# A change to a kernel

A Trainium2 kernel in raw Bass. Each change is traced through the code before it is run; then its result is given, and at the end why.

## The inputs

From the reference program:

~~~python
D_MODEL = 1024
BATCH = 1
SEQ = 256
DEPTH = 1
HEAD_DIM = 64
ROT_DIM = HEAD_DIM // 4
ROPE_THETA = 500000.0
NORM_EPS = 1e-6
NEG_INF = -1e30
BIG = 1e30
A_HEADS = 8
A_BLOCK = 256
A_TOPK = 3
A_QBLOCK = 64
B_HEADS = 8
B_KV_HEADS = 2
B_GROUP = B_HEADS // B_KV_HEADS
CMP_LEN = 32
CMP_STRIDE = 16
CMP_HIDDEN = 256
SLC_BLOCK = 64
SLC_TOPN = 16
WINDOW = 512
B_QBLOCK = 64
PEER_HEADS = 8
PEER_NKEYS = 128
PEER_N = PEER_NKEYS * PEER_NKEYS
PEER_QDIM = 256
PEER_HALF = PEER_QDIM // 2
PEER_TOPK = 16
PEER_CHUNK = 128
A_WIDTH = A_HEADS * HEAD_DIM
B_WIDTH = B_HEADS * HEAD_DIM
B_KV_WIDTH = B_KV_HEADS * HEAD_DIM
N_BRANCH = 2
IN_COLS = 3 * A_WIDTH + B_WIDTH + 6 * B_KV_WIDTH + 3 * B_HEADS + N_BRANCH * D_MODEL
DEPTH_2 = 2
N_MIXERS = 2
N_ATTN_LAYERS = (DEPTH_2 + 1) // 2
N_POOL_LAYERS = DEPTH_2 // 2
GRID_W = 64
EPS = 1e-6
N_HEADS = D_MODEL // HEAD_DIM
N_KV_HEADS = 4
GQA_GROUP = N_HEADS // N_KV_HEADS
Q_BLOCK = 128
ROPE_THETA_2 = 10000.0
ROPE_PAIRS = HEAD_DIM // 4
def setup_inputs(seed=0):
    out = dict(first_inputs(seed))
    for name, value in second_inputs(seed + 1).items():
        if name != "x":
            out[name + "_2"] = value
    return out
def setup_inputs(seed=0):
    import zlib
    import numpy as np
    out = dict(_drawn_inputs(seed))
    spreads = {}
    factors = {'b_merge': 2.994,
     'a_q_g': 4.592,
     'a_k_g': 3.921,
     'b_q_g': 3.898,
     'b_kc_g': 6.066,
     'b_ks_g': 5.519,
     'b_kw_g': 5.397,
     'cmp_pos_k': 4.72,
     'cmp_k_b1': 8.0,
     'cmp_k_b2': 8.0,
     'cmp_v_b1': 5.614,
     'cmp_v_b2': 3.386,
     'attn_norm_2': 4.946,
     'attn_q_gain_2': 8.0,
     'attn_k_gain_2': 7.574,
     'xattn_norm_2': 7.773,
     'mem_norm_2': 5.405,
     'ffn_conv_b_2': 3.004}
    for name, (base, spread) in spreads.items():
        noise = np.random.default_rng([zlib.crc32(name.encode()), seed]).standard_normal(out[name].shape)
        drawn = base * np.exp(spread * noise) if base else spread * noise
        out[name] = __import__('jax').numpy.asarray(drawn.astype(out[name].dtype))
    for name, factor in factors.items():
        out[name] = (out[name] * factor).astype(out[name].dtype)
    return out
~~~

## The kernel

This version passes the check below. Parts that the changes do not touch are left out, as marked.

~~~python
from contextlib import ExitStack
import numpy as np
import concourse.bass as bass
from concourse import mybir
F32 = mybir.dt.float32
F32R = mybir.dt.float32r
U32 = mybir.dt.uint32
BF16 = mybir.dt.bfloat16
ALU = mybir.AluOpType
ACT = mybir.ActivationFunctionType
AXX = mybir.AxisListType.X
P = 128
S = 256
T = S // P
D = 1024
KD = D // P
# ... lines 17 to 34 left out
D_FF = 2816
NF = D_FF // P
POOL_WINDOWS = (2, 4, 8, 16)
GRID_W = 64
UNIT_COLS = 1024
ROT = 16
RAW = 8
NSPLIT = 4
# ... lines 43 to 65 left out
UNITS = weight_units()
UNIT = {name: n for n, name in enumerate(UNITS)}
CHOICE = UNIT[("wq", 0)]
WIN_END = UNIT[("mg", 0)]
CMP0, CMP_END = UNIT[("cmp", 0, 0)], UNIT[("cmp", 1, 3)] + 1
UP0, UP2 = UNIT[("up", 0)], UNIT[("up", 2)]
FIRST2 = UNIT[("xk", 1, 0)]
PRELOAD = 48
ALONE, ALONE_END = FIRST2, len(UNITS)
# ... lines 75 to 84 left out
def bank_groups():
# ... lines 86 to 105 left out
    for i in range(DEPTH2):
        if i == 0:
            out += [(("qkt2", m), "a") for m in range(3)] + [(("xvb", 0), "x"), (("qkt2", 3), "a"), (("xvb", 1), "x"), (("qkt2", 4), "a")]
            for p in range(8):
                out += [(("y2", p), "d"), (("pt2", p), "t")]
        else:
            out += [(("pm", g), "d") for g in range(2)] + [(("xk", 1, 2), "a")] + [(("pm", g), "d") for g in range(2, 4)]
# ... lines 113 to 119 stand in the diff
RING = 4
def freed(q):
    who = GROUPS[q][1]
    return who, sum(1 for _, w in GROUPS[:q + 1] if w == who)
FILLED = {"attn": 0, "ffn0": 1, "x1": 3}
NORMS = ["norm1", "mem", "norm2", "attn", "x0", "ffn0", "pool", "x1", "ffn1", "final"]
TURNS = ["norm1", "norm2", "mem0", "mem1", "attn", "x0", "ffn0", "x1", "ffn1"]
GAINS_OF = TURNS + ["pool"]
BY_FACTORS = ("norm1", "norm2", "ffn1")
# ... lines 129 to 131 left out
SPREAD = ("norm2", "ffn1")
HT_BEGINS = {"x0": 16, "ffn0": 16, "x1": 16, "ffn1": 16}
# ... lines 134 to 136 left out
    def __init__(self, at=0):
        self.at = at
# ... lines 139 to 144 left out
CONV, BMERGE, PKEYS = SM.take(DEPTH2 * 2 * NF * 4), SM.take(2 * KD), SM.take(2 * NKEYS)
# ... lines 146 to 151 left out
def block_stack(nc: bass.Bass, x, mem, weights, expert_u, expert_v, small, layer1, band, wide_gains, out):
    with ExitStack() as ctx:
        def sb(name, shape, dt=F32):
            return ctx.enter_context(nc.sbuf_tensor(name, shape, dt))
        def sem(name):
            return ctx.enter_context(nc.semaphore(name))
# ... lines 158 to 166 left out
        wsplit = sb("wsplit", [P, NSPLIT, 2, UNIT_COLS], F32R)
# ... lines 168 to 175 left out
        def HT_at(name):
            at = HT_BEGINS.get(name, 0)
            return HT_room[:, at:at + 2 * KD * S].rearrange("p (b k s) -> p b k s", b=2, k=KD)
# ... lines 179 to 183 left out
        conv = smalls[:, CONV].rearrange("p (i f c) -> p i f c", i=DEPTH2, c=4)
# ... lines 185 to 187 left out
        def tensor(scope, name, *dims, dt=F32):
            return scope.enter_context(nc.sbuf_tensor(name, [P, *dims], dt))
# ... lines 190 to 196 left out
        def f32(ap):
            return ap.bitcast(F32)
# ... lines 199 to 207 left out
        inner = ExitStack()
# ... lines 209 to 221 left out
        c.at = 20 * S
        rtmp1 = area(attn1, c, 2, T, 8, ROT)
        c.at = 20 * S
# ... lines 225 to 229 left out
        c.at = 20 * S + 2048
# ... lines 231 to 244 left out
        inner = ExitStack()
# ... lines 246 to 309 left out
        X2 = tensor(second, "X2", T, D)
        H2 = tensor(second, "H2", T, D)
        inner = ExitStack()
# ... lines 313 to 320 left out
        inner = ExitStack()
        oT = tensor(inner, "oT", 2, KD, S, dt=F32R)
# ... lines 323 to 325 left out
        qkv = tensor(inner, "qkv", T, QKV)
        qkv_flat = qkv[:, :, :].rearrange("p t n -> p (t n)")
        qxT = qkv_flat[:, 0:KD * S].rearrange("p (k t) -> p k t", k=KD)
        qkT2 = tensor(inner, "qkT2", 12, S)
        rtmp2 = tensor(inner, "rtmp2", T, 4, 8, 2, 16)
        late = ExitStack()
        memk_lo = tensor(late, "memk_lo", KD, S, dt=F32R)
        late.close()
        probs2 = tensor(inner, "probs2", 3072)
        c = Columns()
        Pr2, PT2 = area(probs2, c, 4, T, S), area(probs2, c, 2, T, S)
        sq2 = probs2[:, 0:2 * T * 512].rearrange("p (b t n) -> p b t n", b=2, t=T)
        hstat2 = tensor(inner, "hstat2", 3, T, 20)
        inner.close()
# ... lines 340 to 345 stand in the diff
            heads = slice(8 * n, 8 * n + width // HD)
            return src[:, :, 512 * n:512 * n + width], sq[:, n % 2, :, 0:width], [st[:, w, :, heads] for w in range(3)]
        def head_block1(n):
            return head_block(n, NORMED, projq, sq1, hstat1)
# ... lines 350 to 352 left out
        def sb_raw(u):
            slot = u % RAW
            if u < FIRST2:
                return raw0[:, slot, :] if slot < 4 else raw1a[:, slot - 4, :]
            return raw1b[:, slot, :] if slot < 4 else raw0[:, slot - 4, :]
# ... lines 358 to 360 left out
        w_landed = [sem(f"w_landed{s}") for s in range(RAW)]
        w_hi, w_freed = sem("w_hi_made"), sem("w_freed")
        w_lo_up0 = sem("w_lo_of_first_up_by_pool")
        w_lo_out, w_lo_cmp = sem("w_lo_out_by_vector"), sem("w_lo_odd_of_compression_by_vector")
        w_lo_alone, ropeg_made = sem("w_lo_odd_by_vector"), sem("rope_gains_made")
# ... lines 366 to 376 left out
        bank_full = sem("bank_full")
        bank_freed = {"a": sem("bank_freed_by_scalar"), "d": sem("bank_freed_by_vector")}
# ... lines 379 to 396 left out
        hot_by_d, hot_by_p, hot_by_a = sem("hot_by_vector"), sem("hot_by_pool"), sem("hot_by_scalar")
        ones_made = sem("ones_made")
        hot_full, hot_out = sem("hot_full"), sem("hot_out")
        a_full, a_lo = sem("a_full"), sem("a_low_half_copied")
# ... lines 401 to 407 stand in the diff
        chain = sem("vector_chain")
        stored = [sem(f"stored{n}") for n in range(2 * T)]
        def bank(name):
            return PS[4 + GROUP[name] % RING]
        def wait_full(eng, name):
            eng.wait_ge(bank_full, sum(1 for n, _ in GROUPS[:GROUP[name] + 1] if n[0] not in ("ya", "yb", "y2", "pt2", "yx", "xvb", "held") and n != ("mg", 7)))
        def wait_freed(eng, name):
# ... lines 415 to 420 left out
                eng.wait_ge(t_out, JOBS["self"] + 2 * (name[1] + 1))
            else:
                eng.wait_ge(bank_freed[who], count)
        def wait_wide(eng, name):
# ... lines 425 to 431 stand in the diff
                return w_lo_out, (u - UP2) // 2 + 1
            if u == UP0:
                return w_lo_up0, 1
# ... lines 435 to 441 stand in the diff
            if CHOICE <= u < FIRST2:
                return w_lo_choice, (u - CHOICE) // 2 + 1
            return w_lo_even, u // 2 + 1 - (1 if u > UP0 else 0) - (0 if u < CHOICE else (FIRST2 - CHOICE) // 2)
        def wait_expert_slot(eng, u):
# ... lines 446 to 457 left out
        def wait_first_units_used(eng):
            for u in (CHOICE - 2, FIRST2 - 2, FIRST2 - 1):
                eng.wait_ge(*lo_made(u))
        def units_to(name):
            kind, at = name[0], name[1:]
            last = {
# ... lines 464 to 470 stand in the diff
        def units_of_turn(name):
            first = {"norm1": ("win", 0, 0), "norm2": ("wq", 0), "attn": ("qkv", 0, 0), "x": ("xq",), "ffn": ("ffu",)}
            key = first.get(name) or first.get(name[:-1])
            return UNIT[key if name in first else key + (int(name[-1]), 0)] + (2 if name in FILLED else 3) if key else 0
        def units_in_front_of_turn(name):
            return units_of_turn(name) - (1 if name in ("x0", "ffn1") else 0)
# ... lines 477 to 482 left out
        WO_SPLIT = UNIT["wo", 0] + 1
        def split_word(name):
            return (name[:-1], int(name[-1])) if name[-1].isdigit() else (name,)
        def tok(t):
            return slice(t * P, (t + 1) * P)
        def heads_v(at, h):
            return slice(at - NORMED + h * HD, at - NORMED + (h + 1) * HD)
# ... lines 490 to 508 left out
        def self_jobs():
            for p in range(8):
                for i in range(2):
                    kv = 2 * (p // 4) + i
                    vat = (N_HEADS + N_KV + kv) * HD
                    yield dict(
                        scale=hstat2[:, 2, :, 2 * p + i],
# ... lines 516 to 551 left out
        def win_parts(n, t):
            end = min(512 * (n + 1), PROJ)
            parts = []
# ... lines 555 to 564 left out
        def _(sp):
            def load(n, u):
                sp.dma_start(sb_raw(u), weights[n]).then_inc(w_landed[u % RAW], 16)
            def load_turns(n0, n1):
                with sp.Fori(n0 // RAW, n1 // RAW) as i:
                    for s in range(RAW):
                        made, count = lo_made(n0 + s - RAW)
                        sp.wait_ge(made, i * (RAW // 2) + (count - n0 // 2))
                        load(i * RAW + s, n0 + s)
            def load_units(u0, u1):
                for u in range(u0, u1):
                    sp.wait_ge(*lo_made(u - RAW))
                    load(u, u)
# ... lines 578 to 590 left out
            for e in range(BEFORE):
                sp.wait_ge(*lo_made(FIRST2 - RAW + e))
# ... lines 593 to 632 left out
            for i in range(PRELOAD, NKEYS // 2):
# ... lines 634 to 640 left out
                elif n < 6:
                    sp.dma_start(X2[:, n - 4, :], park[0][:, (n - 4) * D:(n - 3) * D]).then_inc(in_x2, 16)
# ... lines 643 to 651 left out
            n = FIRST2 + RAW
            sp.wait_ge(k_parked, 16)
            for t in range(T):
                sp.wait_ge(v_parked[t], 16)
            load_units(n, n + RAW)
            sp.dma_start(kv_in[:, :, :], park[1:3].rearrange("w p d -> p w d")).then_inc(in_kv, 16)
            load_units(n + RAW, n + 2 * RAW)
            sp.dma_start(wideg[:, :, :], wide_gains).then_inc(in_wide, 16)
# ... lines 660 to 668 stand in the diff
                sp.dma_start(out[0, tok(t), cols], H2[:, t, cols]).then_inc(stored[2 * t + h], 16)
            for done in stored:
                sp.wait_ge(done, 16)
        @block.tensor
        def _(pe):
            state = {"frees": 0}
            def mm(out, lhsT, rhs, start, stop, **kw):
                ins = pe.matmul(out, lhsT, rhs, start=start, stop=stop, **kw)
                if state["frees"]:
                    ins.then_inc(w_freed, 1)
                    state["frees"] = 0
                return ins
            def mm3(out, left, right, start, stop, **kw):
                for n, (a, b) in enumerate(((0, 0), (0, 1), (1, 0))):
                    ins = mm(out, left(a), right(b), start and n == 0, stop and n == 2, **kw)
                return ins
            def weights_of(*name):
                u = UNIT[name]
                pe.wait_ge(*lo_made(u))
                state["frees"] = u not in (0, FIRST2)
# ... lines 689 to 691 left out
            def open_bank(name):
                q = GROUP[name]
                if q >= RING:
                    wait_freed(pe, GROUPS[q - RING][0])
                return PS[4 + q % RING]
# ... lines 697 to 699 left out
            def turn_second_by_factors(name, H, X, b, fill):
                keep_busy(b, fill)
                for c in range(KD):
                    if c % 4 == 0:
                        pe.wait_ge(norm_h, 2 * T * NORMS.index(name) + c // 4 + 1)
                    pe.transpose(turned_chunk(name, c)[:, tok(0)], H[:, 0, c * P:(c + 1) * P], ident)
                pe.wait_ge(norm_h, 2 * T * (NORMS.index(name) + 1))
                for n in range(4):
                    for c in (n, n + 4):
                        ins = pe.matmul(turned_chunk(name, c)[:, tok(1)], X[:, 1, c * P:(c + 1) * P], diagonal, start=True, stop=True)
                    ins.then_inc(norm_t, 1)
# ... lines 711 to 741 left out
            def wait_turned(name, k):
                if name is not None:
                    pe.wait_ge(norm_d, KD * TURNS.index(name) + k + 1)
            def feature_tile(out, unit, src, fresh=None):
                w = tiles_of(weights_of(*unit), k=KD)
                for k in range(KD):
                    wait_turned(fresh, k)
                    ins = mm3(out, lambda a: w(a)[:, k, :], lambda b: src[:, b, k, :], k == 0, k == KD - 1)
                return ins
            def feature_groups(kind, units, groups, src, fresh=None):
                for g in groups:
                    b = open_bank(kind + (g,))
# ... lines 754 to 759 stand in the diff
                        pe.wait_ge(half_lo, q + 1)
                        w = lambda part: wsplit[:, q, part, :].rearrange("p (k n) -> p k n", k=2)
                    else:
                        w = tiles_of(weights_of("win", 0, q), k=2)
                    wait_turned(fresh, 2 * q + k)
                    for t in range(T):
                        mm3(banks[t][:, :], lambda a: src[:, a, 2 * q + k, tok(t)], lambda b: w(b)[:, k, :], q == k == 0, False)
            def token_major(kind, blocks, src, fresh, last_width=512):
                for n in range(blocks):
                    banks = [open_bank((kind, n, t)) for t in range(T)]
                    width = last_width if n == blocks - 1 else 512
                    for q in range(4):
                        if (kind, n) == ("win", 0) and q < IN_HALVES:
                            unit_by_halves(q, banks, src, fresh)
                            continue
                        w = tiles_of(weights_of(kind, n, q), k=2)
                        wait_turned(fresh if n == 0 else None, 2 * q + 1)
                        for t in range(T):
# ... lines 778 to 780 left out
                            if q == 3:
                                ins.then_inc(bank_full, 1)
# ... lines 783 to 808 left out
            def turn_heads(ms):
                for m in ms:
# ... lines 811 to 815 left out
                    ins.then_inc(bank_full, 1)
            def compressed_keys():
                b = open_bank(("kcT",))
                pe.wait_ge(cmp_key, 1)
                mm(b[:, 0:N_CMP], flat(kvc[0:N_CMP, 0, :, :]), ident[0:N_CMP, 0:N_CMP], True, True).then_inc(bank_full, 1)
            def compressed_scores():
# ... lines 822 to 829 left out
                ins.then_inc(bank_full, 1)
            def turn_compressed():
# ... lines 832 to 835 left out
                ins.then_inc(bank_full, 1)
# ... lines 837 to 1122 left out
            def early_step(e, k):
# ... lines 1124 to 1129 left out
                if k == KD - 1:
                    ins.then_inc(bank_full, 1)
# ... lines 1132 to 1136 left out
            for m in range(3):
# ... lines 1138 to 1141 left out
                ins.then_inc(bank_full, 1)
# ... lines 1143 to 1187 left out
            pe.sem_inc(a_v, BEGIN)
# ... lines 1189 to 1201 left out
            def mem_key(g, c):
# ... lines 1203 to 1209 left out
                if c == 1:
                    ins.then_inc(bank_full, 1)
# ... lines 1212 to 1217 left out
            for m in range(5):
# ... lines 1219 to 1226 left out
                ins.then_inc(bank_full, 1)
# ... lines 1228 to 1231 left out
            for i in range(DEPTH2):
                if i:
# ... lines 1234 to 1236 left out
                    for g in range(4):
# ... lines 1238 to 1244 left out
                        ins.then_inc(bank_full, 1)
                    def maps(t, g2, w):
# ... lines 1247 to 1253 left out
                        ins.then_inc(bank_full, 1)
# ... lines 1255 to 1260 left out
                if i:
                    turn_unscaled(X2, lambda h: pe.wait_ge(pool_done, T * (h + 1)))
                else:
                    turn_unscaled(X2, lambda h: pe.wait_ge(wide_out, 4 * WIDE.index("wo") + 3 + h))
                if i:
                    mem_key(3, 1)
                feature_groups(("xq", i), ("xq", i), range(3), HT_at(f"x{i}"), f"x{i}")
# ... lines 1268 to 1270 left out
                    pe.wait_ge(in_kv, 16)
                attention(f"x{i}", lambda: feature_groups(("xq", i), ("xq", i), [3], HT_at(f"x{i}")))
                wide(f"xo{i}", ("xo", i), oT, KD, lambda k: wait_freed(pe, ("yx", i, k // 2)))
                if i == 0:
# ... lines 1275 to 1286 stand in the diff
            def lo_turn(i, n0, slots):
                for s in slots:
                    pool.wait_ge(w_hi, i * RAW + (s + 1))
                    pool.tensor_tensor(wsplit[:, s % NSPLIT, 1, :], sb_raw(n0 + s), f32(wsplit[:, s % NSPLIT, 0, :]),
                                       ALU.subtract).then_inc(lo_made(n0 + s)[0], 1)
            odd = range(1, RAW, 2)
# ... lines 1293 to 1301 left out
            lo_turn(WIN_END // RAW, WIN_END, odd)
            with pool.Fori(CMP_END // RAW, UP0 // RAW) as i:
                lo_turn(i, CMP_END, odd)
            for u in range(UP0, UP2):
                pool.wait_ge(w_hi, u + 1)
                pool.tensor_tensor(wsplit[:, u % NSPLIT, 1, :], sb_raw(u), f32(wsplit[:, u % NSPLIT, 0, :]),
                                   ALU.subtract).then_inc(lo_made(u)[0], 1)
            with pool.Fori(CHOICE // RAW, FIRST2 // RAW) as i:
                lo_turn(i, CHOICE, range(RAW))
# ... lines 1311 to 1318 left out
            def u_second_part(s):
                pool.tensor_tensor(wsplit[:, s, 1, :], raw0[:, s, :], f32(wsplit[:, s, 0, :]), ALU.subtract).then_inc(u_lo, 1)
            pool.wait_ge(u_lo, 1)
            pool.wait_ge(u_hi, 2)
            u_second_part(1)
            with pool.Fori(1, (NKEYS - EARLY) // 2) as i:
# ... lines 1325 to 1330 stand in the diff
            def split_to(u1):
                for u in range(split[0], min(u1, limit[0])):
                    act.wait_ge(w_landed[u % RAW], 16 * (u // RAW + 1))
                    if FIRST2 <= u < FIRST2 + NSPLIT:
                        wait_expert_slot(act, u)
                    elif u >= NSPLIT:
                        act.wait_ge(w_freed, u - NSPLIT + 1)
                    if UNITS[u][0] == "pool":
                        act.wait_ge(pool_scaled, UNITS[u][1] + 1)
                    act.activation(wsplit[:, u % NSPLIT, 0, :], sb_raw(u), ACT.Copy).then_inc(w_hi, 1)
                    split[0] = u + 1
            def full(name):
                split_to(units_to(name) + 3)
                wait_full(act, name)
# ... lines 1345 to 1377 left out
            def norm_out(name, dst):
                i, n = TURNS.index(name), GAINS_OF.index(name)
                for c in range(KD):
# ... lines 1381 to 1384 left out
                    act.activation(dst[:, 0, c, :], turned_chunk(name, c), ACT.Copy, scale=gains[:, n, c:c + 1]).then_inc(norm_a, 1)
            def first_half_out(u):
                act.wait_ge(w_landed[u], 16)
                act.activation(wsplit[:, u, 0, 0:512], sb_raw(u)[:, 0:512], ACT.Copy).then_inc(half_hi, 1)
            def second_half_out(u):
                act.activation(wsplit[:, u, 0, 512:1024], sb_raw(u)[:, 512:1024], ACT.Copy).then_inc(w_hi, 1)
                split[0] = u + 1
            def first_norm_out():
                for c in range(KD):
# ... lines 1394 to 1400 left out
                    act.activation(HT[:, 0, c, :], first_chunk(c), ACT.Copy, scale=gains[:, 0, c:c + 1]).then_inc(norm_a, 1)
            def copy_bank(name, dst, width=512, rows=P, scale=1.0):
# ... lines 1403 to 1406 left out
                act.activation(dst, src, ACT.Copy, scale=scale).then_inc(bank_freed["a"], 1)
            def head_roots(k, group, hd, sq, st, ahead=0):
# ... lines 1409 to 1413 left out
                act.activation(st[1], st[0], ACT.Sqrt, bias=eps, scale=1.0 / HD).then_inc(head_root, 1)
            def attention(use, last_queries):
                _, _, Pb, Tb = USES[use]
                j0 = JOBS[use]
                def exponentials(h):
# ... lines 1419 to 1422 left out
                    for t in range(T):
                        ins = act.activation(Pb[:, j % 3, t, :], PS[h][:, t * S:(t + 1) * S], ACT.Exp, bias=att[:, 0, j % 4, t:t + 1],
                                             scale=stat[:, 4 + t:5 + t], accum_out=att[:, 1, j % 4, t:t + 1])
                    ins.then_inc(s_exp, 1)
                def turned_out(h):
# ... lines 1428 to 1431 left out
                    act.activation(flat(Tb[:, j % 2, :, :]), PS[h][:, :], ACT.Copy).then_inc(t_out, 1)
# ... lines 1433 to 1441 left out
            def attention_by_pairs(use):
# ... lines 1443 to 1445 left out
                for step in range(n + 2):
                    if (use, step) == ("ab", 0):
                        full(("qkt", 3))
                    if step < n:
                        for i in range(2):
# ... lines 1451 to 1454 left out
                            for t in range(T):
                                w = seen(use, t)
                                src = Sb[step % 2][:, i, t, 0:w] if Sb is not None else pair_bank(use, j)[:, t * S:(t + 1) * S]
                                scale = -1.0 if Sb is not None else jobs[2 * step + i]["scale"][:, t:t + 1]
                                ins = act.activation(Pb[:, j % 4, t, 0:w], src, ACT.Exp, bias=att[:, 0, j % 4, t:t + 1],
                                                     scale=scale, accum_out=att[:, 1, j % 4, t:t + 1])
# ... lines 1461 to 1468 left out
                    if 1 <= step <= n:
                        for i in range(2):
# ... lines 1471 to 1475 left out
                            act.activation(flat(Tb[:, j % slots, :, :])[:, 0:n_out], turned_bank(use, j)[:, 0:n_out],
                                           ACT.Copy).then_inc(t_out, 1)
# ... lines 1478 to 1532 left out
            def last_heads_out():
                full(("qkt", 6))
                for j in range(2):
                    ins = act.activation(qkT[:, 12 + j, :], bank(("qkt", 6))[:, j * S:(j + 1) * S], ACT.Copy,
                                         scale=hc1[:, 3 + j:4 + j])
# ... lines 1538 to 1541 left out
            for n in range(12, 16):
# ... lines 1543 to 1545 left out
                act.activation(mgate[:, n % KD, 1, :], src, ACT.Sigmoid,
                               bias=smalls[:, BMERGE][:, n:n + 1]).then_inc(last_gate_made, 1)
# ... lines 1548 to 1580 left out
            for t in range(T):
                for h in range(2):
                    wait_wide_done(act, "xv0", t, h)
                    act.activation(Hp[:, t, h * 512:(h + 1) * 512], PS[2 * t + h][:, :], ACT.Copy).then_inc(wide_out, 1)
# ... lines 1585 to 1589 left out
            act.activation(hT32_moved[:, :, :], hT32[:, :, :], ACT.Copy).then_inc(hT_moved, 1)
            def early_gelu(e):
                full(("ua", e))
                act.activation(early_a[:, e, :], bank(("ua", e))[:, 0:S], ACT.Gelu_apprx_tanh).then_inc(bank_freed["a"], 1)
# ... lines 1594 to 1614 left out
            for g in range(S // 4):
# ... lines 1616 to 1618 left out
                act.activation(gates[:, :, 4 * g:4 * g + 4], PS[g % 2][:, :].rearrange("p (i t) -> p i t", t=4),
                               ACT.Copy).then_inc(hot_out, 1)
# ... lines 1621 to 1625 left out
            def first_part(landed, turn, used, count, made, slot, src):
                act.wait_ge(landed, turn)
                act.wait_ge(used, count)
                act.activation(wsplit[:, slot, 0, :], src, ACT.Copy).then_inc(made, 1)
            def gelu(e, s):
                act.wait_ge(a_full, e + (1 - EARLY))
                act.wait_ge(a_w, e + (BEGIN - 1))
                act.activation(act_e[:, s, :], PS[s][:, S:2 * S], ACT.Copy).then_inc(a_lo, 1)
# ... lines 1634 to 1636 left out
            for e in range(2):
# ... lines 1638 to 1640 left out
                act.activation(wsplit[:, 2 + e, 0, :], v_raw(e), ACT.Copy).then_inc(v_hi, 1)
# ... lines 1642 to 1679 left out
            for t in range(T):
                wait_freed(act, ("xvb", t))
                act.dma_start(park[4][:, t * D:(t + 1) * D], H2[:, t, :]).then_inc(v_parked[t], 16)
# ... lines 1683 to 1685 left out
            for i in range(DEPTH2):
                if i:
                    norm_sums_by_halves("pool", X2, H2, after_wide("ffd0"))
                    split_to(UNIT["pool", 0] + 2)
                    for g in range(4):
# ... lines 1691 to 1693 left out
                        for c in range(2):
                            ct = 2 * g + c
                            ins = act.activation(oT[:, 0, ct, :], bank(("pm", g))[:, c * S:(c + 1) * S], ACT.Copy,
                                                 scale=gains[:, GAINS_OF.index("pool"), ct:ct + 1])
# ... lines 1698 to 1701 left out
                norm_out(f"x{i}", HT_at(f"x{i}"))
                split_to(units_of_turn(f"x{i}"))
                norm_sums(f"x{i}", X2, H2, (lambda t: act.wait_ge(pool_done, 2 * T)) if i else (lambda t: wait_wide(act, "wo")))
# ... lines 1705 to 1707 left out
                for g in range(3):
                    copy_bank(("xq", i, g), qxT[:, 2 * g:2 * g + 2, :], scale=X_HD ** -0.5)
# ... lines 1710 to 1714 left out
                    act.dma_start(f32(memk_lo[:, :, :]).rearrange("p k s -> p (k s)"), park[6]).then_inc(in_memk, 16)
                    act.dma_start(kv_in[:, 0, 0:512], park[3][:, 0:512]).then_inc(in_k1, 16)
                split_to(units_to(("xo", i)) + 2)
                norm_sums_by_halves(f"ffn{i}", X2, H2, after_wide(f"xo{i}"))
                split_to(units_of_turn(f"ffn{i}"))
# ... lines 1720 to 1743 stand in the diff
            act.wait_ge(final_inv, 1)
            act.activation(H2[:, 1, 0:512], with_gain[:, 1, :], ACT.Copy, scale=stat[:, 5:6]).then_inc(final_a, 1)
            act.wait_ge(final_a, 1)
            act.dma_start(out[0, tok(1), 0:512], H2[:, 1, 0:512]).then_inc(stored[2], 16)
        @block.vector
        def _(dve):
# ... lines 1750 to 1756 stand in the diff
                    split[0] = u + 1
            def full(name):
                split_to(units_to(name) + 3)
                wait_full(dve, name)
            def link(ins):
                ins.then_inc(chain, 1)
                links[0] += 1
                dve.wait_ge(chain, links[0])
            def parts(hi, lo, src):
                link(dve.tensor_copy(hi, src))
                return dve.tensor_tensor(lo, src, f32(hi), ALU.subtract)
            def row_scales(name):
                for t in range(T):
                    dve.wait_ge(norm_root, T * NORMS.index(name) + t + 1)
                    link(dve.reciprocal(stat[:, 4 + t:5 + t], stat[:, 2 + t:3 + t]))
                    dve.sem_inc(norm_h, 2)
# ... lines 1773 to 1782 left out
            def norm_out(name, dst):
                i, n = TURNS.index(name), GAINS_OF.index(name)
                for b in range(4):
                    split_to(units_in_front_of_turn(name))
                    for c in (2 * b, 2 * b + 1):
                        dve.wait_ge(norm_a, KD * i + (c + 1 if name in SPREAD else 2 * b + 2))
                        dve.scalar_tensor_tensor(out=dst[:, 1, c, :], in0=turned_chunk(name, c),
                                                 scalar=gains[:, n, c:c + 1], in1=f32(dst[:, 0, c, :]), op0=ALU.mult,
                                                 op1=ALU.subtract).then_inc(norm_d, 1)
                split_to(units_of_turn(name))
            def first_half_out(u):
                dve.wait_ge(half_hi, u + 1)
                dve.tensor_tensor(wsplit[:, u, 1, 0:512], sb_raw(u)[:, 0:512], f32(wsplit[:, u, 0, 0:512]),
                                  ALU.subtract).then_inc(half_lo, 1)
            def second_half_out(u):
                dve.wait_ge(w_hi, u + 1)
                dve.tensor_tensor(wsplit[:, u, 1, 512:1024], sb_raw(u)[:, 512:1024], f32(wsplit[:, u, 0, 512:1024]),
                                  ALU.subtract).then_inc(lo_made(u)[0], 1)
                split[0] = u + 1
            def first_norm_out():
                for c in range(KD):
# ... lines 1804 to 1808 left out
                    dve.scalar_tensor_tensor(out=HT[:, 1, c, :], in0=first_chunk(c), scalar=gains[:, 0, c:c + 1],
                                             in1=f32(HT[:, 0, c, :]), op0=ALU.mult, op1=ALU.subtract).then_inc(norm_d, 1)
            def copy_bank(name, dst, src):
                full(name)
                dve.tensor_copy(dst, src).then_inc(bank_freed["d"], 1)
            def wide_read(name, dst):
                if name == "ffd0":
                    split_to(units_to(split_word(name)))
                    dve.wait_ge(in_wide, 16)
                    for g in range(2):
                        u = UNIT["pool", g]
                        dve.wait_ge(w_landed[u % RAW], 16 * (u // RAW + 1))
                        w = sb_raw(u).rearrange("p (u c n) -> p u c n", u=2, c=2)
                        scale = wideg[:, 0, g * 512:(g + 1) * 512].rearrange("p (u n) -> p u n", u=2)
                        dve.tensor_tensor(w, w, scale.unsqueeze(2).to_broadcast([P, 2, 2, S]), ALU.mult).then_inc(pool_scaled, 1)
                split_to(units_to(split_word(name)) + 2)
                for t in range(T):
                    for h in range(2):
                        wait_wide_done(dve, name, t, h)
                        o = dst[:, t, h * 512:(h + 1) * 512]
                        dve.tensor_tensor(o, o, PS[2 * t + h][:, :], ALU.add).then_inc(wide_out, 1)
# ... lines 1830 to 1834 left out
            def head_norm(k, hd, sq, st, kinds, ahead):
# ... lines 1836 to 1838 left out
                dve.tensor_reduce(st[0], sq.rearrange("p t (h d) -> p t h d", d=HD), AXX, ALU.add).then_inc(head_sum, 1)
# ... lines 1840 to 1853 left out
                dve.tensor_tensor(hv[:, :, :, 8:16], by_cos[:, :, :, 8:16], by_sin[:, :, :, 0:8], ALU.add).then_inc(head_done, 1)
# ... lines 1855 to 1867 left out
            def head_sums(k, n, sq, st):
                dve.wait_ge(head_sq, k + 1)
                dve.tensor_reduce(st[0], sq.rearrange("p t (h d) -> p t h d", d=HD), AXX, ALU.add).then_inc(head_sum, 1)
            def query_block(n):
# ... lines 1872 to 1884 left out
                dve.sem_inc(head_done, 1)
# ... lines 1886 to 1899 left out
            def last_queries_out():
                full(("qkt", 3))
                dve.tensor_scalar(qkT[:, 6:8, :], bank(("qkt", 3))[:, :].rearrange("p (a b) -> p a b", a=2),
                                  qcol[:, 1:2], None, ALU.mult).then_inc(bank_freed["d"], 1)
# ... lines 1904 to 1963 left out
            def attention_by_pairs(use):
# ... lines 1965 to 1976 left out
                def scaled_maxima(p):
                    j, scale = j0 + 2 * p, hstat2[:, 2, :, 2 * p:2 * p + 2].rearrange("p t i -> p i t")
# ... lines 1979 to 2194 left out
            dve.tensor_tensor(tv[:, :, :, :], tv[:, :, :, :], gsum[:, 0, :, :].unsqueeze(3).to_broadcast([P, T, 8, TOPK]),
                              ALU.subtract).then_inc(gate_less, 1)
# ... lines 2197 to 2222 left out
            dve.sem_inc(a_w, BEGIN)
            def v_second_part(e, s):
                dve.wait_ge(v_hi, e + 1)
                src = v_raw(e) if isinstance(e, int) else raw0[:, 2 + s, :]
                dve.tensor_tensor(wsplit[:, 2 + s, 1, :], src, f32(wsplit[:, 2 + s, 0, :]),
                                  ALU.subtract).then_inc(v_lo, 1)
            def add_halves(e, s):
                dve.wait_ge(a_lo, e + (1 - EARLY))
                dve.tensor_tensor(act_e[:, s, :], PS[s][:, 0:S], act_e[:, s, :], ALU.add).then_inc(a_sum, 1)
            def weigh(e, s):
# ... lines 2233 to 2247 left out
                dve.tensor_tensor(wexp[:, s, 1, :], act_e[:, s, :], f32(wexp[:, s, 0, :]), ALU.subtract).then_inc(a_w, 1)
# ... lines 2249 to 2251 left out
            for e in range(1, EARLY):
                weigh(e, e % 2)
                if e == EARLY - 1:
                    dve.wait_ge(u_hi, 1)
                    dve.tensor_tensor(wsplit[:, 0, 1, :], raw0[:, 0, :], f32(wsplit[:, 0, 0, :]), ALU.subtract).then_inc(u_lo, 1)
# ... lines 2257 to 2278 left out
            for t in range(T):
                for h in range(2):
                    wait_wide_done(dve, "peer", t, h)
                    o = X2[:, t, h * 512:(h + 1) * 512]
                    dve.tensor_tensor(o, o, PS[4 + 2 * t + h][:, :], ALU.add).then_inc(wide_out, 1)
# ... lines 2284 to 2297 left out
            for i in range(DEPTH2):
                if i:
                    norm_scale("pool", X2, H2)
                    split_to(UNIT["pool", 0] + 2)
                    for g in range(4):
                        dve.wait_ge(pool_hi, g + 1)
                        for c in range(2):
                            ct = 2 * g + c
                            ins = dve.scalar_tensor_tensor(
                                out=oT[:, 1, ct, :], in0=bank(("pm", g))[:, c * S:(c + 1) * S],
                                scalar=gains[:, GAINS_OF.index("pool"), ct:ct + 1], in1=f32(oT[:, 0, ct, :]),
                                op0=ALU.mult, op1=ALU.subtract).then_inc(pool_lo, 1)
                        dve.wait_ge(pool_lo, 2 * g + 2)
                        dve.sem_inc(bank_freed["d"], 1)
                    for g2 in range(2):
                        for t in range(T):
                            full(("py", t, g2))
                            o = X2[:, t, g2 * 512:(g2 + 1) * 512]
                            dve.tensor_tensor(o, o, bank(("py", t, g2))[:, :], ALU.add).then_inc(pool_done, 1)
                            dve.wait_ge(pool_done, T * g2 + t + 1)
                            dve.sem_inc(bank_freed["d"], 1)
                norm_out(f"x{i}", HT_at(f"x{i}"))
                split_to(units_to(("xq", i, 2)) + 3)
                row_scales(f"x{i}")
                attention(f"x{i}", units_to(("xq", i, 3)) + 3)
# ... lines 2323 to 2351 stand in the diff
                inverse = dve.reciprocal(stat[:, 4 + t:5 + t], stat[:, 2 + t:3 + t])
                if t == 0:
                    link(inverse)
                    dve.wait_ge(final_gain, 1)
                    dve.tensor_scalar(H2[:, 0, 0:512], with_gain[:, 0, :], stat[:, 4:5], None, ALU.mult).then_inc(final_h, 1)
# ... lines 2357 to 2359 left out
                dve.scalar_tensor_tensor(out=H2[:, t, 512:1024], in0=X2[:, t, 512:1024], scalar=stat[:, 4 + t:5 + t],
# ... lines 2361 to 2369 left out
def rows(w, n, k):
    full = np.zeros((w.shape[0], n), np.float32)
# ... lines 2372 to 2375 left out
    at = np.cumsum([0, 512, 512, 512, 512, 128, 128, 128, 128, 128, 128, 24])
# ... lines 2377 to 2412 left out
def tables():
# ... lines 2414 to 2428 left out
    for g, w in enumerate(POOL_WINDOWS):
        for t in range(S):
            lo, hi = max(t - w // 2, 0), min(t + w - w // 2, S)
# ... lines 2432 to 2439 left out
def lay_out(a):
# ... lines 2441 to 2446 left out
    conv = np.stack([np.concatenate([a["ffn_conv_w_2"][i], a["ffn_conv_b_2"][i][None]]) for i in range(DEPTH2)])
    conv = conv.reshape(DEPTH2, 4, 2 * NF, P).transpose(3, 0, 2, 1).reshape(P, -1)
# ... lines 2449 to 2481 left out
~~~

## The check

Each version is built for the chip and then run in the instruction-level simulator with its race detector on. The run must end, and the outputs must be finite and agree with the reference within bounds. A version can fail by a data race, a semaphore race, a deadlock, NaN or inf, wrong values, a read of memory that it has not written, or a refusal by the build. The simulator fills memory that was never written with NaN and refuses most reads of bytes that still belong to an earlier tile. The race detector takes semaphore waits and drains, with what follows from them, as order. Queue order serves between TensorE's matmuls and transposes, except in the row-tile case below; on another engine it does not order a compute instruction's write after an earlier compute instruction's read, whatever the distance. It also counts as data races, when nothing orders them, two engines on one PSUM bank and 32-partition quadrant, reads included; two matmuls from different row tiles of one tiling mode into one bank and quadrant; and two Pool instructions in which different Q7 cores both read or both write the same 16 partitions, the cores being counted from each operand's start partition. A wait on an engine's compute instruction covers its earlier compute instructions. Most reads of SBUF or PSUM bytes last written under another tensor's name are refused, padding included.

## Change 1, to the kernel above

~~~diff
--- before.py
+++ after.py
@@ -113,7 +113,7 @@
             out += [(("py", t, g), "d") for g in range(2) for t in range(T)] + [(("xk", 1, 3), "a")]
         out += [(("xq", i, g), "a") for g in range(4)] + [(("yx", i, h), "d") for h in range(X_HEADS)]
         out += [(("xk", 1, 1), "a")] if i == 0 else []
-        out += [(("ffu", i, f), "d") for f in range(NF)]
+        out += [(("ffu", i, f, c), "d") for f in range(NF) for c in range(2)]
     return out
 GROUPS = bank_groups()
 GROUP = {name: q for q, (name, _) in enumerate(GROUPS)}
@@ -340,6 +340,7 @@
         inner = ExitStack()
         ff = tensor(inner, "ff", 2, NF, S, dt=F32R)
         cv = tensor(inner, "cv", 2, 2, S)
+        up_r = tensor(inner, "up_r", 2, S)
         inner.close()
         def head_block(n, end, src, sq, st):
             width = min(512, end - 512 * n)
@@ -401,7 +402,10 @@
         a_sum, a_gelu = sem("a_halves_added"), sem("a_gelu")
         a_mul, a_hi = sem("a_times_gates"), sem("a_hi_made")
         a_w, a_v = sem("a_weighted"), sem("a_times_v")
-        conv_a, conv_d, conv_s, conv_m = sem("conv_mid"), sem("conv_sum"), sem("conv_silu"), sem("conv_mul")
+        up_right, up_added = sem("up_right_half_copied"), sem("up_halves_added")
+        w_lo_ffu = sem("w_lo_of_odd_ffn_up_by_pool")
+        conv_a, conv_d, conv_s, conv_m = sem("conv_mid"), sem("conv_sum"), sem("conv_silu"), sem("conv_low_half")
+        conv_y, conv_h = sem("conv_product"), sem("conv_high_half")
         pool_hi, pool_lo = sem("pool_hi"), sem("pool_lo")
         pool_done, final_h = sem("pool_done"), sem("final_h")
         final_gain, final_inv, final_a = sem("final_times_gain"), sem("final_root_inverted"), sem("final_by_scalar")
@@ -425,7 +429,11 @@
             eng.wait_ge(wide_out, 4 * (WIDE.index(name) + 1))
         def wait_wide_done(eng, name, t, h):
             eng.wait_ge(wide_done, 4 * WIDE.index(name) + 2 * t + h + 1)
+        def by_pool_in_ffn(u):
+            return UNITS[u][0] == "ffu" and UNITS[u][2] % 2 == 1
         def lo_made(u):
+            if by_pool_in_ffn(u):
+                return w_lo_ffu, UNITS[u][1] * NF + UNITS[u][2] // 2 + 1
             if u % 2 and u < WIN_END:
                 return w_lo_win, u // 2 + 1
             if u % 2 and UP2 <= u < CHOICE:
@@ -435,7 +443,7 @@
             if u % 2 and CMP0 <= u < CMP_END:
                 return w_lo_cmp, (u - CMP0) // 2 + 1
             if u % 2 and ALONE <= u < ALONE_END:
-                return w_lo_alone, (u - ALONE) // 2 + 1
+                return w_lo_alone, (u - ALONE) // 2 + 1 - sum(by_pool_in_ffn(v) for v in range(ALONE, u))
             if u % 2:
                 left_out = (CMP_END - CMP0 if u >= CMP_END else 0) + (CHOICE - UP2 if u >= CHOICE else 0)
                 return w_lo_odd, u // 2 + 1 - WIN_END // 2 - left_out // 2
@@ -464,7 +472,7 @@
                 "win": lambda: ("win", at[0], 3), "qkv": lambda: ("qkv", at[0], 3), "xv1": lambda: ("xv1", at[0], 3), "mg": lambda: ("mg", 2 * at[0] + 1),
                 "hid": lambda: ("cmp", at[0], 3), "up": lambda: ("up", at[0]), "pq": lambda: ("wq", 2 * at[0] + 1),
                 "xk": lambda: ("xk", at[0], 2 * at[1] + 1), "xq": lambda: ("xq", at[0], 2 * at[1] + 1),
-                "ffu": lambda: ("ffu", at[0], 2 * at[1] + 1), "py": lambda: ("pool", 0),
+                "ffu": lambda: ("ffu", at[0], 2 * at[1] + at[2]), "py": lambda: ("pool", 0),
                 "out": lambda: ("out", KD - 1), "wo": lambda: ("wo", KD - 1), "xv": lambda: ("xv", at[0], KD - 1),
                 "xo": lambda: ("xo", at[0], KD - 1), "ffd": lambda: ("ffd", at[0], NF - 1)}
             return UNIT[last[kind]()] + 1 if kind in last else 0
@@ -660,9 +668,7 @@
             load_units(n + 2 * RAW, n + 4 * RAW)
             sp.wait_ge(k_parked, 32)
             sp.dma_start(bandm[:, :, :], band).then_inc(in_band, 16)
-            whole = len(UNITS) // RAW * RAW
-            load_turns(n + 4 * RAW, whole)
-            load_units(whole, len(UNITS))
+            load_units(n + 4 * RAW, len(UNITS))
             for n, (t, h) in enumerate(((0, 0), (0, 1), (1, 1))):
                 sp.wait_ge(final_h, n + 1)
                 cols = slice(h * 512, (h + 1) * 512)
@@ -754,6 +760,23 @@
                     for c in range(2):
                         ins = feature_tile(b[:, c * S:(c + 1) * S], units + (2 * g + c,), src, fresh if g == c == 0 else None)
                     ins.then_inc(bank_full, 1)
+            def ffn_up_tiles(i, src, fresh):
+                for f in range(NF):
+                    for c in range(2):
+                        b = open_bank(("ffu", i, f, c))
+                        u = UNIT["ffu", i, 2 * f + c]
+                        pe.wait_ge(w_hi, u + 1)
+                        state["frees"] = True
+                        hi, lo = (wsplit[:, u % NSPLIT, part, :].rearrange("p (k n) -> p k n", k=KD) for part in range(2))
+                        both = b[:, :].rearrange("p (b n) -> p b n", b=2)
+                        for k in range(KD):
+                            if f == c == 0:
+                                wait_turned(fresh, k)
+                            mm(both, hi[:, k, :], src[:, :, k, :], k == 0, k == KD - 1, skip_group_check=True)
+                        pe.wait_ge(*lo_made(u))
+                        for k in range(KD):
+                            ins = mm(b[:, 0:S], lo[:, k, :], src[:, 0, k, :], False, k == KD - 1, skip_group_check=True)
+                        ins.then_inc(bank_full, 1)
             def unit_by_halves(q, banks, src, fresh):
                 for k in range(2):
                     if k == 0:
@@ -1275,12 +1298,12 @@
                     pe.wait_ge(in_memk, 32)
                     mem_key(1, 0)
                 if i:
-                    turn_second_by_factors("ffn1", H2, X2, open_bank(("ffu", 1, 0)), 6)
+                    turn_second_by_factors("ffn1", H2, X2, open_bank(("ffu", 1, 0, 0)), 6)
                 else:
                     turn("ffn0", H2)
                 if i == 0:
                     mem_key(1, 1)
-                feature_groups(("ffu", i), ("ffu", i), range(NF), HT_at(f"ffn{i}"), f"ffn{i}")
+                ffn_up_tiles(i, HT_at(f"ffn{i}"), f"ffn{i}")
                 wide(f"ffd{i}", ("ffd", i), ff, NF, lambda k: pe.wait_ge(conv_m, NF * i + k + 1))
         @block.gpsimd
         def _(pool):
@@ -1325,6 +1348,11 @@
                 for s in range(2):
                     pool.wait_ge(u_hi, i * 2 + (s + 1))
                     u_second_part(s)
+            for u in range(ALONE, ALONE_END):
+                if by_pool_in_ffn(u):
+                    pool.wait_ge(w_hi, u + 1)
+                    pool.tensor_tensor(wsplit[:, u % NSPLIT, 1, :], sb_raw(u), f32(wsplit[:, u % NSPLIT, 0, :]),
+                                       ALU.subtract).then_inc(lo_made(u)[0], 1)
         @block.scalar
         def _(act):
             split, limit, halves = [0], [FIRST2], [0]
@@ -1720,24 +1748,34 @@
                 norm_out(f"ffn{i}", HT_at(f"ffn{i}"))
                 if i == 0:
                     copy_bank(("xk", 1, 1), kxT[:, 2:4, :])
-                for f in range(NF + 1):
-                    if f < NF:
-                        full(("ffu", i, f))
-                        if f == NF - 1:
-                            split_to(UNIT["ffd", i, 0] + 4)
+                def conv_silu(f):
+                    act.wait_ge(conv_d, 2 * (NF * i + f + 1))
+                    act.activation(cv[:, f % 2, 0, :], cv[:, f % 2, 0, :], ACT.Silu).then_inc(conv_s, 1)
+                def conv_high(f):
+                    act.wait_ge(conv_y, NF * i + f + 1)
+                    act.activation(ff[:, 0, f, :], cv[:, f % 2, 0, :], ACT.Copy).then_inc(conv_h, 1)
+                for f in range(NF):
+                    for c in range(2):
+                        n = 2 * (NF * i + f) + c
+                        full(("ffu", i, f, c))
+                        if n > 1:
+                            act.wait_ge(up_added, n - 1)
+                        act.activation(up_r[:, c, :], bank(("ffu", i, f, c))[:, S:2 * S], ACT.Copy).then_inc(up_right, 1)
+                        if f and c == 0:
+                            conv_silu(f - 1)
+                        if f and c == 1:
+                            conv_high(f - 1)
+                        if c == 1:
+                            split_to(UNIT["ffu", i, 2 * f + 1] + 5)
                         if f >= 2:
                             act.wait_ge(conv_m, NF * i + f - 1)
-                        for c in range(2):
-                            w = conv[:, i, c * NF + f, :]
-                            ins = act.activation(cv[:, f % 2, c, :], bank(("ffu", i, f))[:, c * S:(c + 1) * S], ACT.Identity,
-                                                 bias=w[:, 3:4], scale=w[:, 1:2])
-                        ins.then_inc(conv_a, 1)
-                    if f:
-                        if f == NF:
-                            split_to(UNIT["ffd", i, 0] + 5)
-                        act.wait_ge(conv_d, NF * i + f)
-                        g = (f - 1) % 2
-                        act.activation(cv[:, g, 0, :], cv[:, g, 0, :], ACT.Silu).then_inc(conv_s, 1)
+                        act.wait_ge(up_added, n + 1)
+                        w = conv[:, i, c * NF + f, :]
+                        act.activation(cv[:, f % 2, c, :], bank(("ffu", i, f, c))[:, 0:S], ACT.Identity,
+                                       bias=w[:, 3:4], scale=w[:, 1:2]).then_inc(conv_a, 1)
+                split_to(UNIT["ffd", i, 0] + 5)
+                conv_silu(NF - 1)
+                conv_high(NF - 1)
                 split_to(units_to(("ffd", i)) + 2)
             norm_sums_by_halves("final", X2, H2, after_wide("ffd1"))
             act.wait_ge(final_gain, 2)
@@ -1750,7 +1788,7 @@
             links, split, limit = [0], [0], [CHOICE]
             def split_to(u1):
                 for u in range(split[0], min(u1, limit[0])):
-                    if u % 2 == 0 and u != UP0 or u < WIN_END or CMP0 <= u < CMP_END or UP2 <= u < CHOICE or ALONE <= u < ALONE_END:
+                    if u % 2 == 0 and u != UP0 or u < WIN_END or CMP0 <= u < CMP_END or UP2 <= u < CHOICE or ALONE <= u < ALONE_END and not by_pool_in_ffn(u):
                         dve.wait_ge(w_hi, u + 1)
                         dve.tensor_tensor(wsplit[:, u % NSPLIT, 1, :], sb_raw(u), f32(wsplit[:, u % NSPLIT, 0, :]),
                                           ALU.subtract).then_inc(lo_made(u)[0], 1)
@@ -2323,29 +2361,43 @@
                 wide_read(f"xo{i}", X2)
                 norm_scale(f"ffn{i}", X2, H2)
                 norm_out(f"ffn{i}", HT_at(f"ffn{i}"))
-                for f in range(NF + 1):
-                    if f < NF:
-                        split_to(units_to(("ffu", i, f)) + 3)
-                        dve.wait_ge(conv_a, NF * i + f + 1)
-                        b = bank(("ffu", i, f))
+                def conv_product(f):
+                    dve.wait_ge(conv_s, NF * i + f + 1)
+                    dve.tensor_tensor(cv[:, f % 2, 0, :], cv[:, f % 2, 0, :], cv[:, f % 2, 1, :], ALU.mult).then_inc(conv_y, 1)
+                def conv_low(f):
+                    dve.wait_ge(conv_h, NF * i + f + 1)
+                    dve.tensor_tensor(ff[:, 1, f, :], cv[:, f % 2, 0, :], f32(ff[:, 0, f, :]), ALU.subtract).then_inc(conv_m, 1)
+                def taps_done(n):
+                    dve.wait_ge(conv_d, n)
+                    dve.sem_inc(bank_freed["d"], 1)
+                split_to(units_to(("ffu", i, 0, 0)) + 3)
+                for f in range(NF):
+                    for c in range(2):
+                        n = 2 * (NF * i + f) + c
+                        u = bank(("ffu", i, f, c))[:, 0:S]
+                        dve.wait_ge(up_right, n + 1)
+                        dve.tensor_tensor(u, u, up_r[:, c, :], ALU.add).then_inc(up_added, 1)
+                        if (f, c) != (0, 0):
+                            taps_done(n)
+                        if f and c == 0:
+                            conv_product(f - 1)
+                        if f and c == 1:
+                            conv_low(f - 1)
+                        dve.wait_ge(conv_a, n + 1)
                         for tap in (0, 2):
-                            for c in range(2):
-                                w = conv[:, i, c * NF + f, tap:tap + 1]
-                                u = b[:, c * S:(c + 1) * S]
-                                o, v = (slice(1, S), slice(0, S - 1)) if tap == 0 else (slice(0, S - 1), slice(1, S))
-                                y = cv[:, f % 2, c, o]
-                                ins = dve.scalar_tensor_tensor(out=y, in0=u[:, v], scalar=w, in1=y, op0=ALU.mult, op1=ALU.add)
+                            w = conv[:, i, c * NF + f, tap:tap + 1]
+                            o, v = (slice(1, S), slice(0, S - 1)) if tap == 0 else (slice(0, S - 1), slice(1, S))
+                            y = cv[:, f % 2, c, o]
+                            ins = dve.scalar_tensor_tensor(out=y, in0=u[:, v], scalar=w, in1=y, op0=ALU.mult, op1=ALU.add)
                             if tap == 0:
                                 link(ins)
                             else:
                                 ins.then_inc(conv_d, 1)
-                        dve.wait_ge(conv_d, NF * i + f + 1)
-                        dve.sem_inc(bank_freed["d"], 1)
-                    if f:
-                        dve.wait_ge(conv_s, NF * i + f)
-                        g = (f - 1) % 2
-                        link(dve.tensor_tensor(cv[:, g, 0, :], cv[:, g, 0, :], cv[:, g, 1, :], ALU.mult))
-                        parts(ff[:, 0, f - 1, :], ff[:, 1, f - 1, :], cv[:, g, 0, :]).then_inc(conv_m, 1)
+                        if c == 0:
+                            split_to(units_to(("ffu", i, f, 1)) + 3)
+                taps_done(2 * NF * (i + 1))
+                conv_product(NF - 1)
+                conv_low(NF - 1)
                 wide_read(f"ffd{i}", X2)
             for t in range(T):
                 dve.wait_ge(norm_root, T * NORMS.index("final") + t + 1)
~~~

### Trace

1. Hunks in order.
- `bank_groups`: ffu groups become (i, f, c), 2·NF per layer, one ring bank each (PS[4..7]).
- New tensor `up_r` [P, 2, S] in the `ff`/`cv` scope.
- New semaphores `up_right`, `up_added`, `w_lo_ffu`, `conv_y`, `conv_h`.
- `lo_made`: odd ffu units count on `w_lo_ffu`; `w_lo_alone` subtracts them.
- `units_to` ffu: unit 2f+c.
- SP: `load_turns` replaced by unrolled `load_units`.
- PE: `ffn_up_tiles`, hi against both parts of `src` into a whole bank, lo into columns 0:S.
- PE call sites use ("ffu", 1, 0, 0) and `ffn_up_tiles`.
- Pool: low halves of odd ffu units.
- ACT: ffn loop with `up_r` copy, Identity, silu, `ff[:, 0]` copy.
- DVE `split_to` skips the Pool units.
- DVE: in-bank add, taps, product, `ff[:, 1]`.

2. Low-half counts. D_FF = 2816, so NF = 22 and each layer has 44 ffu units, 22 with odd index. Pool increments in order of u: layer 0 index 1 gives 0·22+0+1 = 1, index 43 gives 22, layer 1 index 1 gives 23. These match one increment each. Is odd index the same as odd u? `w_lo_even` is unchanged and the `w_lo_alone` subtraction needs it. `weight_units` is left out, so the parity of UNIT["ffu", i, 0] cannot be read. By Python precedence `and not by_pool_in_ffn(u)` binds only to the ALONE clause, so for odd u DVE skips the unit. SP's `load_units` asks `lo_made(u - RAW)` per unit and gets the new semaphore. The Pool write into `wsplit[.., 1, :]` follows `w_hi` u+1, which ACT raises after `w_freed` u−3.

3. Matmuls. `both` is [128, 2, 256], 512 fp32 columns, one bank; `src[:, :, k, :]` is [128, 2, 256]. At k = 0 `start` clears the bank's written-bits and all 512 columns are written, setting them. The lo matmuls carry `start=False` and accumulate on columns 0:256. Left holds hi·src0 + lo·src0, right holds hi·src1, and their sum is the three products of `mm3`. `state["frees"] = True` puts `w_freed` on the first matmul of unit u, which follows all matmuls of u−1; MATMULs complete in program order, per the Trainium skill's TensorE page. One increment per unit, as `weights_of` gave. `wait_turned` on `norm_d` covers both parts of `src`.

4. One bank, group n = 2(22i+f)+c. PE raises `bank_full`. ACT `full(...)`, then reads columns 256:512 and raises `up_right` n+1. DVE waits `up_right` n+1, reads and writes columns 0:256 (one PSUM input, fp32), raises `up_added` n+1. ACT waits `up_added` n+1, reads 0:256, raises `conv_a` n+1. DVE waits `conv_a` n+1, runs taps, raises `conv_d` n+1. At group n+1 `taps_done(n+1)` waits that value and frees the bank. For i=1, (0,0) is skipped, and `taps_done(44)` at the end of layer 0 has freed group 43. Frees total 44 per layer, in order. No two engines share the bank unordered.

5. `up_r` reuse. ACT writes `up_r[:, c]` at n after `act.wait_ge(up_added, n - 1)`, the add of group n−2, last reader of that slot: n=2 waits 1, n=44 waits 43. At n=0 and 44 the bytes alias earlier scopes; the write follows `bank_full` of an ffu group, which follows the `norm_d` chain after the `xo` matmuls. The copy writes it under its own name before DVE reads. It adds 2 KiB; the total cannot be formed.

6. `cv` chain, layer 0. f=1, c=0 (n=2): `conv_silu(0)` waits `conv_d` ≥ 2, taps of n=0,1. DVE `conv_product(0)` waits `conv_s` 1; it reads `cv[.,1]`, whose taps `taps_done(2)` has just awaited. At n=3 `conv_high(0)` waits `conv_y` 1, `conv_low(0)` waits `conv_h` 1. At f=2 ACT rewrites `cv[:, 0, c]` after `conv_m` ≥ 1, which is `conv_low(0)`, downstream of product and high copy. Last trip: `conv_silu(21)` waits 44, raised without further ACT work; `conv_y` 22, `conv_h` 22, `conv_m` 22. PE reads `ff[:, :, k]` after `conv_m` k+1, which follows `conv_h`. Layer 1's first `cv` writes follow PE's `ffd0` wait on `conv_m` 22 through `bank_full`. Tap 0 is linked to tap 2. Each access has its wait.

7. Deadlock in steady state? Let U = UNIT["ffu", i, 0], U+m the unit of group m. `full` calls `split_to(U+m+4)`, making hi up to U+m+3, needing `w_freed` ≥ U+m. `w_freed` skips units 0 and FIRST2, and u−3 must mean that unit u−4 is finished. The expert phase that settles the offset is left out; by `mm`'s design the count u−3 comes from the first matmul of u−3. So `full` needs PE to have started unit U+m, which its `wait_full` needs anyway. At c=1 (m = 2f+1), `split_to(U+m+5)` makes hi of U+m+4, needing the first matmul of unit U+m+1. That needs `w_hi` U+m+2 (made) and the bank of group m−3 freed, done at DVE's group m−2 after its add. ACT finished group m−1 already, so DVE has passed that point. Raw slot of U+m+4 needs lo of U+m−4, long made.

8. DVE splits. After c=0 taps of f, `split_to(U+2f+5)` makes lo of U+2f+4, waiting `w_hi` U+2f+5. ACT makes it in `full(f, 1)` = `split_to(U+2f+5)`, reached after Identity of (f,0), needing PE's start of U+2f+1, whose bank (group 2f−3) is freed. PE needs lo of U+2f+2, made one f earlier, and for f=0 by `split_to(U+4)` ahead of the loop. Pool's odd lows need only `w_hi`. No cycle.

9. Tail. At f=21, c=1, ACT's `split_to(U+48)` makes hi of U+47 and needs PE's first matmul on U+44, assumed here to be ffd unit 0. That matmul comes from `wide("ffd")`, left out, with `pe.wait_ge(conv_m, 22i+k+1)`; k=0 needs `conv_m` 1, long raised, and lo of U+44, made by DVE after (20,0) via `split_to(U+45)`. Then `split_to(ffd0+5)` makes hi of ffd4, needing the start of ffd1: `conv_m` 2 and lo of ffd1 = U+45. DVE's split after (21,0) reaches U+47, covering U+45 and U+46, with `w_hi` U+47 from `full(21,1)`. Both are met. DVE then waits `conv_s` 22, which ACT gives after that split; `wide_read` makes the later lows. The PSUM waits inside `wide` concern the earlier `xo` reads.

10. Start. PE opens ("ffu", 1, 0, 0) early for `keep_busy` and reopens it; group m−4 is a `yx` group, freed before `xo`. For layer 0, group 3 needs ("xk",1,1) freed by ACT's `copy_bank`, ahead of its loop.

11. Weighing. No printed line leaves a race, wrong count or cycle. The riskiest new accesses are ACT's second read of the bank after DVE's in-place add, closed by `act.wait_ge(up_added, n + 1)`, and the `up_r` rewrite, closed by `act.wait_ge(up_added, n - 1)`. Open points lie in unprinted lines: parity of the ffu units, space for `up_r`, the inside of `wide`. The version is expected to pass.

Verdict before the run: it passes the check (chance of passing: 77 in 100).

### Result

The version read memory that it had not written, or went out of bounds.

~~~text
RuntimeError: Attempt to read data for sbuf tensor memk_lo (id: 50) accessed memory that's potentially conflicting with
  - up_r (line 189, 
~~~

## Trying a fix

A read of `memk_lo` (id 50) touched bytes last written as `up_r`; line 189 is given for `up_r`, then the text is cut. Per partition `ff` takes 45056 bytes and `cv` 4096, so `up_r` starts at 49152. `oT`, `qkv`, `qkT2` and `rtmp2` also sum to 49152 (with `QKV` = 1536, likely), where `memk_lo` starts. ACT loads `memk_lo` in layer 0, and the groups ("xk", 1, 2) and ("xk", 1, 3) of layer 1 likely still read it. The added tensor lets the `ffn0` copies overwrite its first 2048 bytes. The repair needs 2 KiB free in both ffn loops. `H2[:, 0, 0:512]` is idle from the transposes until the next norm.

~~~diff
--- before.py
+++ after.py
@@ -341,5 +341,5 @@
         ff = tensor(inner, "ff", 2, NF, S, dt=F32R)
         cv = tensor(inner, "cv", 2, 2, S)
-        up_r = tensor(inner, "up_r", 2, S)
+        up_r = H2[:, 0, 0:2 * S].rearrange("p (c s) -> p c s", c=2)
         inner.close()
         def head_block(n, end, src, sq, st):
~~~

`memk_lo` is no longer overwritten, and no space is added. ACT's first copy into `H2` waits for `bank_full` of the first ffu group, issued after the PE transposes of `H2`. The next norm follows `wide_out`, raised by DVE after its last read of the copy. The risks are a left-out user of `H2` inside the loops and a fault that this one hid, such as a wrong parity of the ffu units. Chance of passing: 80 in 100.

The patched version passed the check.

The run confirms that with `up_r` in `H2` nothing else fails the check; the patched version was not run on a chip. The patch cures the fault and keeps every part of the change. It gives up the separate storage: ACT's next write into row 0 of `H2` must now follow DVE's last add, which ACT's own `act.wait_ge(up_added, n + 1)` in the last trip already gives. That the sizes in front of `memk_lo` are complete, and that layer 1 reads it, were guesses at left-out lines.

## Why change 1 failed

The rule is in the check's text: most reads of SBUF or PSUM bytes last written under another tensor's name are refused. Before the change, `cv` likely ended exactly where `memk_lo` begins, so no tensor of the FFN scope reached it. On that layout chunks k = 0 and 1 of `memk_lo` are the ones hit. `mem_key(3, 1)` under `if i:` is a printed call after the ffn0 loop; the lines of its body that would read `memk_lo` are left out. A chip would likely be harmed too: those matmuls would take up-projection sums as low parts (not run).

The trace in hindsight. Step 5 went wrong: "At n=0 and 44 the bytes alias earlier scopes; the write follows `bank_full` of an ffu group". It ordered the write after earlier readers and took every aliased tensor for dead by ffn0. It never asked which tensor lay under `up_r`, and it dropped the layout with "the total cannot be formed", although only an offset was needed.

The printed code pointed to the answer: `late.close()` follows `memk_lo` directly, a DMA in ACT's layer loop fills it, and two of the ("xk", 1, ...) groups come after layer 0's ffu groups. No step visited `memk_lo`. Step 11 listed only "space for `up_r`" as open, not its placement. The patched version passed with the semaphore counts of steps 2, 4 and 6 to 9 unchanged.

To carry over. When a change adds a tensor to an SBUF scope that reuses the bytes of closed scopes, add up its offset and name the tensor beneath it. Then check for reads of that tensor after the new first write, not only before it.
